# A change to a kernel

A Trainium2 kernel in raw Bass. Each change is traced through the code before it is run; then its result is given, and at the end why.

## The inputs

From the reference program:

~~~python
D_MODEL = 1024
BATCH = 1
SEQ = 128
DEPTH = 2
DEC_BATCH = 1
DEC_SEQ = 128
PAST_LEN = 128
GRID_W = 64
N_HEADS = 8
KV_HEADS = 2
GROUP = N_HEADS // KV_HEADS
HEAD_DIM = 64
ATTN_WIDTH = N_HEADS * HEAD_DIM
KV_WIDTH = KV_HEADS * HEAD_DIM
Q_BLOCK = 128
ROPE_THETA = 10000.0
GLA_HEADS = 4
GLA_DK = 64
GLA_DV = 128
GLA_KW = GLA_HEADS * GLA_DK
GLA_VW = GLA_HEADS * GLA_DV
GLA_RANK = 16
GLA_GATE_NORM = 16.0
GLA_CHUNK = 16
N_EXPERTS = 16
N_GROUPS = 4
EXPERTS_PER_GROUP = N_EXPERTS // N_GROUPS
TOP_K = 2
D_EXPERT = 512
NORM_EPS = 1e-6
IN_SPLIT_WIDTHS = (ATTN_WIDTH, KV_WIDTH, KV_WIDTH, GLA_KW, GLA_KW, GLA_VW, GLA_VW, GLA_RANK, GLA_RANK, D_MODEL, D_MODEL)
IN_WIDTH = ATTN_WIDTH + 2 * KV_WIDTH + 2 * GLA_KW + 2 * GLA_VW + 2 * GLA_RANK + 2 * D_MODEL
kernel_name = 'hybrid_diffusion_gqa_gla_groupmoe_step'
_drawn_inputs = setup_inputs
def setup_inputs(seed: int = 0) -> dict:
    key = jax.random.key(seed)
    ks = jax.random.split(key, 26)
    f32 = jnp.float32
    nrm = lambda k, shape, s=1.0: jax.random.normal(k, shape, f32) * s
    return {
        'x_prompt': nrm(ks[0], (BATCH, SEQ, D_MODEL)),
        'x_sample': nrm(ks[1], (DEC_BATCH, DEC_SEQ, D_MODEL)),
        'cache_k': nrm(ks[2], (DEC_BATCH, DEPTH, PAST_LEN, KV_HEADS, HEAD_DIM)),
        'cache_v': nrm(ks[3], (DEC_BATCH, DEPTH, PAST_LEN, KV_HEADS, HEAD_DIM)),
        'state_gla': nrm(ks[4], (DEC_BATCH, DEPTH, 2, GLA_HEADS, GLA_DK, GLA_DV)),
        'c': nrm(ks[5], (DEC_BATCH, D_MODEL)),
        'c_ctx': nrm(ks[6], (D_MODEL,)),
        'norm1': 1.0 + nrm(ks[7], (DEPTH, D_MODEL), 0.02),
        'norm2': 1.0 + nrm(ks[8], (DEPTH, D_MODEL), 0.02),
        'w_ada': nrm(ks[9], (DEPTH, D_MODEL, 6 * D_MODEL), 0.5 * D_MODEL ** -0.5),
        'b_ada': nrm(ks[10], (DEPTH, 6 * D_MODEL), 0.02),
        'w_in': nrm(ks[11], (DEPTH, D_MODEL, IN_WIDTH), D_MODEL ** -0.5),
        'q_norm': 1.0 + nrm(ks[12], (DEPTH, HEAD_DIM), 0.02),
        'k_norm': 1.0 + nrm(ks[13], (DEPTH, HEAD_DIM), 0.02),
        'gla_w2': nrm(ks[14], (DEPTH, 2, GLA_RANK, GLA_KW), GLA_RANK ** -0.5),
        'gla_b': nrm(ks[15], (DEPTH, 2, GLA_KW), 0.1),
        'gla_norm': 1.0 + nrm(ks[16], (DEPTH, GLA_DV), 0.02),
        'w_pa': nrm(ks[17], (DEPTH, ATTN_WIDTH, D_MODEL), ATTN_WIDTH ** -0.5),
        'w_pb': nrm(ks[18], (DEPTH, GLA_VW, D_MODEL), GLA_VW ** -0.5),
        'w_out': nrm(ks[19], (DEPTH, D_MODEL, D_MODEL), D_MODEL ** -0.5),
        'router_w': nrm(ks[20], (D_MODEL, N_EXPERTS), D_MODEL ** -0.5),
        'router_bias': nrm(ks[21], (N_EXPERTS,), 0.01),
        'w_gate': nrm(ks[22], (DEPTH, N_EXPERTS, D_MODEL, D_EXPERT), D_MODEL ** -0.5),
        'w_up': nrm(ks[23], (DEPTH, N_EXPERTS, D_MODEL, D_EXPERT), D_MODEL ** -0.5),
        'w_down': nrm(ks[24], (DEPTH, N_EXPERTS, D_EXPERT, D_MODEL), D_EXPERT ** -0.5),
    }
def setup_inputs(seed=0):
    import zlib
    import numpy as np
    out = dict(_drawn_inputs(seed))
    spreads = {}
    factors = {'q_norm': 7.451, 'k_norm': 2.742, 'cache_k': 8.0, 'cache_v': 8.0}
    for name, (base, spread) in spreads.items():
        noise = np.random.default_rng([zlib.crc32(name.encode()), seed]).standard_normal(out[name].shape)
        drawn = base * np.exp(spread * noise) if base else spread * noise
        out[name] = __import__('jax').numpy.asarray(drawn.astype(out[name].dtype))
    for name, factor in factors.items():
        out[name] = (out[name] * factor).astype(out[name].dtype)
    return out
~~~

## The kernel

This version passes the check below. Parts that the changes do not touch are left out, as marked.

~~~python
from contextlib import ExitStack
import numpy as np
import concourse.bass as bass
from concourse import mybir
F32 = mybir.dt.float32
I32 = mybir.dt.int32
ALU = mybir.AluOpType
ACT = mybir.ActivationFunctionType
AX = mybir.AxisListType.X
P = 128
T = 128
S = 2
NT = S * T
LAYERS = 2
D = 1024
KT = D // P
KH = KT // 2
HD = 64
# ... lines 19 to 24 left out
DK = 64
DV = 128
RANK = 16
NE = 16
NG = 4
# ... lines 30 to 41 left out
IN_UNITS = [(0, 512), (512, 512), (1024, 512), (1536, 288), (GQ0, 512)]
TM_CHUNKS = 2 * 4
LR_COPIES = 3
GATE_UNITS = [(GA0, 512), (GA0 + 512, 512), (GB0, 512), (GB0 + 512, 512)]
RING = 6
# ... lines 47 to 59 stand in the diff
LPARAMS = [("state", GH * DV), ("ck", P), ("cv", P), ("w2", 2 * GH * DK), ("qn", HD), ("kn", HD), ("gln", DV)]
def offsets(parts):
    at, out = 0, {}
    for name, n in parts:
# ... lines 64 to 66 left out
CO, CW = offsets(CONSTS)
C_LATE = CO["dec_f"][0]
PO, PW = offsets(PARAMS)
LO, LW = offsets(LPARAMS)
HOLE = ("none", 0)
def fill_list(l):
    gates = [("gate", c) for c in range(8)]
# ... lines 74 to 84 left out
def ada_before_experts(l):
    return ADA * (l + 1) if l + 1 < LAYERS else ADA * (l + 1) - 2
# ... lines 87 to 100 left out
ORDER = dense_order()
PLACE = {key: n for n, key in enumerate(ORDER)}
BEFORE = [PLACE[(w[0], "ada", w[1])] + 1 for w in (window(l)[-1] for l in range(LAYERS))]
def build(nc, xT, consts, params, lparams, w_ada, w_in, w_pa, w_pb, w_out, w_gate, w_up, w_down,
          yT, new_k, new_v, new_state):
    ctx = ExitStack()
    with ctx:
        def sb(name, shape, dt=F32):
            return ctx.enter_context(nc.sbuf_tensor(name, shape, dt))
        def sem(name):
            return ctx.enter_context(nc.semaphore(name))
        ring = sb("ring", [P, RING, UNIT])
        cst = sb("cst", [P, CW])
# ... lines 114 to 121 left out
        st = sb("st", [P, T])
# ... lines 123 to 125 left out
        adarow = sb("adarow", [P, 512])
        mod = sb("mod", [P, LAYERS, 48, S])
        modA = sb("modA", [P, 2, KT, S])
        cs = sb("cs", [P, KT, 32])
# ... lines 130 to 135 stand in the diff
        qe, ke = (mixer[:, la_cols + i * LV_COLS:la_cols + (i + 1) * LV_COLS].rearrange("p (v t) -> p v t", t=T)
                  for i in range(2))
        lpar = mixer[:, la_cols + 2 * LV_COLS:]
        ereg = more[:, 0, 0:2048].rearrange("p (a n) -> p a n", a=2)
# ... lines 140 to 143 left out
        def C(name):
            at, n = CO[name]
            return cst[:, at:at + n]
        def PR(name):
            at, n = PO[name]
            return par[:, at:at + n]
        def LP(name):
            at, n = LO[name]
            return lpar[:, at:at + n]
        ident, ones = C("ident"), C("ones")
# ... lines 154 to 163 left out
        tmf = tmq
        hg = tmf[:, 0:1024].rearrange("p (k n) -> p k n", k=KT)
        yy = tmf[:, 1024:2048]
        eg = tmf[:, 2048:2560].rearrange("p (a n) -> p a n", a=2)
# ... lines 168 to 180 stand in the diff
        moe_full = [[sem(f"moe_full{l}_{u}") for u in range(RING)] for l in range(LAYERS)]
        more_full = [[sem(f"more_full{l}_{u}") for u in MORE] for l in range(LAYERS)]
        cond_exp, cs_ready = sem("cond_exp"), sem("cs_ready")
        ada_rows, ada_copied, ada_cols, ada_mod = sem("ada_rows"), sem("ada_copied"), sem("ada_cols"), sem("ada_mod")
        sq_act, sq_dve, ssum, xr_ready = sem("sq_act"), sem("sq_dve"), sem("ssum"), sem("xr_ready")
        gain_ready = sem("gain_ready")
        var_ready, rsq_ready = sem("var_ready"), sem("rsq_ready")
        h_dve, h_act = sem("h_dve"), sem("h_act")
        proj, proj_copied, proj_lr, lr_copied = sem("proj"), sem("proj_copied"), sem("proj_lr"), sem("lr_copied")
        la_mm, la_min, la_ln, la_ready = sem("la_mm"), sem("la_min"), sem("la_ln"), sem("la_ready")
        gg_exp, gg_ready = sem("gg_exp"), sem("gg_ready")
        gqk_mm, gq_copied, gk_copied = sem("gqk_mm"), sem("gq_copied"), sem("gk_copied")
        k_normed, qk_ready = sem("k_normed"), sem("qk_ready")
        att_t, att_copied = sem("att_t"), sem("att_copied")
        scored, maxed, exped, normed = sem("scored"), sem("maxed"), sem("exped"), sem("normed")
        prob_t, prob_copied, att_o, att_o_copied = sem("prob_t"), sem("prob_copied"), sem("att_o"), sem("att_o_copied")
        gate_mm, gate_exp, gate_sig = sem("gate_mm"), sem("gate_exp"), sem("gate_sig")
        g_dec, g_exp, g_qz, g_kst = sem("g_dec"), sem("g_exp"), sem("g_qz"), sem("g_kst")
        g_qe, g_ke, g_lev, g_st, g_o, g_o_copied = (sem("g_qe"), sem("g_ke"), sem("g_lev"), sem("g_st"), sem("g_o"),
                                                    sem("g_o_copied"))
        g_kt, g_kt_copied, g_sf_copied = sem("g_kt"), sem("g_kt_copied"), sem("g_sf_copied")
        g_normed, g_nt, g_nt_copied = sem("g_normed"), sem("g_nt"), sem("g_nt_copied")
        pa_mm, pa_used, pb_mm, merged = sem("pa_mm"), sem("pa_used"), sem("pb_mm"), sem("merged")
        out_mm, x_mid, x_done = sem("out_mm"), sem("x_mid"), sem("x_done")
        r_rows, r_copied, r_sum = sem("r_rows"), sem("r_copied"), sem("r_sum")
        r_log, r_exp_in, h2_t, h2_copied = sem("r_log"), sem("r_exp_in"), sem("h2_t"), sem("h2_copied")
# ... lines 207 to 213 stand in the diff
        m_dn = [[sem(f"m_dn{l}_{half}") for half in range(2)] for l in range(LAYERS)]
        m_act, m_at, m_at_copied = per_layer("m_act"), per_layer("m_at"), per_layer("m_at_copied")
        m_dy, m_y, m_scat, m_x = per_layer("m_dy"), per_layer("m_y"), per_layer("m_scat"), per_layer("m_x")
        kv_out, st_out, y_out = sem("kv_out"), sem("st_out"), sem("y_out")
        dve_step, act_step, pool_step = sem("dve_step"), sem("act_step"), sem("pool_step")
        def unit_src(key):
            _, kind, n = key
            l = key[0]
            rows = lambda w: w.rearrange("(k p) n -> p k n", p=P)
            if kind == "ada":
                return rows(w_ada[l])[:, :, n * 512:(n + 1) * 512]
            if kind in ("in", "gates"):
                at, w = (IN_UNITS if kind == "in" else GATE_UNITS)[n]
# ... lines 227 to 251 left out
        def _(sp):
# ... lines 253 to 255 left out
            def expert_unit(l, pr, u, full, in_more=False):
                for j in range(2):
                    if u < 4:
                        kh, e = u // 2, u % 2
# ... lines 260 to 273 left out
            def pass_end(l, q):
# ... lines 275 to 277 left out
                with sp.Fori(MORE_PAIR + 2, PAIRS) as pr:
                    pair(l, pr, expert_use(l, q + pr))
            n = 0
            for l in range(LAYERS):
                while n < BEFORE[l]:
# ... lines 283 to 288 stand in the diff
                    n += 1
                    if n == RING:
                        sp.dma_start(cst[:, C_LATE:CW], consts[:, C_LATE:CW]).then_inc(in_d, 16)
                sp.wait_ge(merged, 4 * (l + 1))
# ... lines 293 to 295 left out
                sp.wait_ge(h2_t, 4 * (l + 1))
# ... lines 297 to 301 left out
                passes = sp.snap(sp.value_load(npass[0:1, l:l + 1], min_val=1, max_val=4))
# ... lines 303 to 316 left out
        def _(pe):
# ... lines 318 to 384 left out
            for l in range(LAYERS):
# ... lines 386 to 438 left out
                for s in range(S):
# ... lines 440 to 453 left out
                    for v in range(KVH):
# ... lines 455 to 459 left out
                        for g in range(G):
                            at = g * nk
# ... lines 462 to 480 left out
                        for g in range(G):
                            r = HD * (g % 2)
                            for j in range(nb):
                                val = (LP("cv") if j else tm[:, s, V0:VE])[:, v * HD:(v + 1) * HD]
                                mm = pe.matmul(ps[r:r + HD, 4, (g // 2) * T:(g // 2 + 1) * T], val,
                                               probt[:, (g * nb + j) * T:(g * nb + j + 1) * T],
                                               start=j == 0, stop=j == nb - 1)
# ... lines 488 to 494 stand in the diff
                    if i:
                        pe.wait_ge(g_exp, n)
                    last = ((512, 512, 0),) if s == 0 else ((512, 384, 0), (LV_COLS + T, T, 384))
                    for half, parts in enumerate((((0, 512, 0),), last)):
# ... lines 499 to 586 left out
                win = window(l)
# ... lines 588 to 606 left out
                        mm.then_inc(r_log, 1)
                ada_b(*win[1])
                for w in win[2:3]:
                    ada_a(*w)
# ... lines 611 to 647 stand in the diff
                        for e in range(2):
                            u = 2 * kh + e
                            if u not in MORE:
                                pe.wait_ge(moe_full[l][u], q * 32 + 32)
                            elif in_more:
                                pe.wait_ge(more_full[l][u], pss * 32 + 32)
# ... lines 654 to 660 stand in the diff
                                for e in range(2):
                                    r = e * SLOTS
                                    mm = pe.matmul(ps[r:r + SLOTS, half, :].rearrange("p (j n) -> p j n", j=2),
                                                   hg[:, k, r:r + SLOTS],
                                                   gu_unit(l, kh, e, in_more)[:, :, kk, half * 256:(half + 1) * 256],
                                                   start=k == 0, stop=k == KT - 1)
                            if kh:
# ... lines 668 to 675 stand in the diff
                            mm = pe.matmul(ps[r:r + SLOTS, 2 + n, :], at_[:, k, r:r + SLOTS],
# ... lines 677 to 691 stand in the diff
                            for k in range(2):
                                for n in range(2):
                                    mm = down(k, n)
                            mm.then_inc(m_dn[l][0], 1)
                        else:
# ... lines 697 to 727 stand in the diff
            def link(ins):
                steps[0] += 1
                ins.then_inc(act_step, 1)
                act.wait_ge(act_step, steps[0])
            def copy(out, in_, scale=1.0):
                return act.activation(out, in_, ACT.Copy, scale=scale)
# ... lines 734 to 739 left out
            def modulate(l, n):
                act.wait_ge(gain_ready, 2 * l + n + 1)
                for k in range(4, KT):
                    if k % 2 == 0:
                        act.wait_ge(xr_ready, 4 * (2 * l + n) + k - 3)
                    for s in range(S):
                        c = slice(s * T, (s + 1) * T)
                        ins = act.activation(h[:, k, c], h[:, k, c], ACT.Identity, bias=mod[:, l, 24 * n + k, s:s + 1],
# ... lines 748 to 781 left out
            for l in range(LAYERS):
# ... lines 783 to 821 left out
                for s in range(S):
# ... lines 823 to 830 left out
                    for v in range(KVH):
# ... lines 832 to 835 left out
                        for g in range(G):
                            at = g * nk
                            ins = act.activation(prob[:, at:at + nk], ps[:, at // 512, at % 512:at % 512 + nk], ACT.Exp,
# ... lines 839 to 903 left out
                copy(rrow, ps[:, 1, 0:NT]).then_inc(r_copied, 1)
                act.wait_ge(r_sum, l + 1)
                act.activation(rt[:, 1, :, :], rt[:, 1, :, :], ACT.Exp, scale=-1.0).then_inc(r_exp_in, 1)
                for b in range(4):
                    act.wait_ge(h2_t, 4 * l + b + 1)
                    copy(sgb[:, 2 * b:2 * b + 2, :], ps[:, 2 + b, :].rearrange("p (a n) -> p a n", a=2)).then_inc(h2_copied, 1)
# ... lines 910 to 930 stand in the diff
                        act.activation(eg[:, half, :], ps[:, half, 0:256], ACT.Sigmoid).then_inc(m_sig[l], 1)
                    for half in range(2):
                        act.wait_ge(m_at[l], q * 2 + 2 + half)
                        act.wait_ge(m_dn[l][half], q + 1)
# ... lines 935 to 954 stand in the diff
            def link(ins):
                steps[0] += 1
                ins.then_inc(dve_step, 1)
                dve.wait_ge(dve_step, steps[0])
            def rows(ap, shape):
                return ap.unsqueeze(1).to_broadcast(shape)
            def each(ap, shape):
                return ap.unsqueeze(len(shape) - 1).to_broadcast(shape)
            def inv_rms(work, n, src, step):
                v, y, t = work
                dve.tensor_scalar(v, src, 1.0 / n, EPS, ALU.mult, ALU.add).then_inc(var_ready, 1)
# ... lines 966 to 990 left out
            def norm_mod(l, n):
# ... lines 992 to 994 left out
                for k in range(4):
                    for s in range(S):
                        c = slice(s * T, (s + 1) * T)
                        ins = dve.tensor_scalar(h[:, k, c], h[:, k, c], modA[:, n, k, s:s + 1],
# ... lines 999 to 1030 left out
            for l in range(LAYERS):
# ... lines 1032 to 1061 left out
                dve.tensor_tensor(t1, v, rows(C("cos"), [P, 10, HD]), ALU.mult)
                for c in range(2):
                    ins = dve.tensor_tensor(t2[:, :, :, c, :], v5[:, :, :, 1 - c, :],
# ... lines 1065 to 1084 left out
                for hh in range(2):
                    for d in range(2):
                        ins = dve.tensor_copy(gqk[d * DK:(d + 1) * DK, 1, hh::2, :],
# ... lines 1088 to 1110 left out
                def gla_q(i):
# ... lines 1112 to 1118 left out
                    ins = dve.tensor_tensor(qe, qz, e[:, 0:LV_COLS].rearrange("p (v t) -> p v t", t=T), ALU.mult)
                    if i >= GH:
                        if i > GH:
                            dve.wait_ge(g_o, n)
                        ins = dve.tensor_tensor(qin[:, :], gqk[:, 0, hh, s * T:(s + 1) * T],
                                                e[:, LV_COLS:LV_COLS + T], ALU.mult)
                    ins.then_inc(g_qe, 1)
                def gla_mask(i):
# ... lines 1127 to 1134 stand in the diff
                        ins = dve.tensor_tensor(ps[:, 2 + a, :], ps[:, 2 + a, :], m[:, a, :], ALU.mult)
                    link(ins)
                    dve.tensor_reduce(st[:, :], ps[:, 2:4, :].rearrange("p a (v t) -> p t (a v)", v=4), AX,
                                      ALU.add).then_inc(g_st, 1)
# ... lines 1139 to 1169 left out
                for k in range(KT):
                    dve.wait_ge(out_mm, KT * l + k + 1)
                    for s in range(S):
                        c, at = slice(s * T, (s + 1) * T), (k // 4) * NT + s * T
                        ins = dve.scalar_tensor_tensor(x[:, k, c], ps[:, 4 + k % 4, at:at + T], mod[:, l, 16 + k, s:s + 1],
# ... lines 1175 to 1180 left out
                dve.tensor_reduce(rt[:, 1, :, :], ps[:, 1, NT:2 * NT].rearrange("p (s q n) -> p s n q", s=S, q=4)[:, :, 0:NE, :],
                                  AX, ALU.add).then_inc(r_sum, 1)
                dve.wait_ge(r_exp_in, l + 1)
                sel, score, biased, t3, t4 = (rt[:, i, :, :] for i in (0, 1, 2, 3, 4))
                one_over_one_plus(score)
                link(dve.tensor_tensor(biased, score, rows(PR("bias_r"), [P, S, NE]), ALU.add))
                bg = rt[:, 2, :, :].rearrange("p s (g e) -> p (s g) e", g=NG)
                pairs = rs[:, 96:144].rearrange("p (g n) -> p g n", n=6)
                dve.tensor_tensor(pairs[:, :, 0:3], bg[:, :, 0:3], bg[:, :, 1:4], ALU.add)
                dve.tensor_tensor(pairs[:, :, 3:5], bg[:, :, 0:2], bg[:, :, 2:4], ALU.add)
# ... lines 1191 to 1224 stand in the diff
                link(dve.tensor_tensor(gates, gates, each(sm[:, 8:10], [P, S, NE]), ALU.mult))
                for w in window(l)[2:]:
                    ada_bias(*w)
# ... lines 1228 to 1246 stand in the diff
                def activate(q):
                    for half in range(2):
                        dve.wait_ge(m_sig[l], q * 2 + 2 + half)
                        dve.wait_ge(m_at[l], q * 2 + 1)
                        gate, up, e = ps[:, half, 0:256], ps[:, half, 256:512], eg[:, half, :]
                        dve.tensor_tensor(e, e, gate, ALU.mult).then_inc(m_silu[l], 1)
                        dve.wait_ge(m_silu[l], q * 2 + 1 + half)
                        dve.tensor_tensor(aa[:, half, :], e, up, ALU.mult).then_inc(m_act[l], 1)
                def add_experts(q):
                    for f in range(4):
                        dve.wait_ge(m_scat[l], q * 4 + f + 2)
                        for j in range(2):
# ... lines 1259 to 1278 stand in the diff
        def _(pool):
            for l in range(LAYERS):
                if l:
                    pool.wait_ge(x_done, l)
                pool.dma_start(lpar, lparams[l]).then_inc(in_lp, 16)
                pool.wait_ge(k_normed, 2 * l + 1)
                pool.dma_start(new_k[l], tm[:, 0, K0:V0]).then_inc(kv_out, 16)
                pool.dma_start(new_v[l], tm[:, 0, V0:VE]).then_inc(kv_out, 16)
                def queries(i):
                    s, hh = i // GH, i % GH
# ... lines 1289 to 1295 stand in the diff
                    q = gqk[:, 0, hh, s * T:(s + 1) * T].unsqueeze(1).to_broadcast([P, LEVELS, T])
                    pool.tensor_tensor(qz, q, C("side").rearrange("p (v t) -> p v t", t=T), ALU.mult).then_inc(g_qz, 1)
                queries(0)
                for i in range(8):
# ... lines 1300 to 1317 left out
def shape_constants():
    c = np.zeros((P, CW), np.float32)
    def put(name, v):
        at, n = CO[name]
        c[:, at:at + n] = v
# ... lines 1323 to 1327 left out
    for v in range(LEVELS):
        half = P >> (v + 1)
# ... lines 1330 to 1333 left out
        m.append((u // (2 * half) == t // (2 * half)) & (u // half != t // half))
        q.append(right == (u < DK))
    put("dec_f", np.concatenate(f + [u > t, u <= t], 1))
    put("dec_b", np.concatenate(b + [u < t, u >= t], 1))
# ... lines 1338 to 1344 stand in the diff
    put("cos", np.concatenate([np.cos(row), np.cos(row), np.cos(col), np.cos(col)], 1))
    put("sin", np.concatenate([-np.sin(row), np.sin(row), -np.sin(col), np.sin(col)], 1))
    put("order_g", np.arange(NG, 0, -1)[None])
    put("order_e", np.arange(NE, 0, -1)[None])
    return c
def kernel(**inputs):
# ... lines 1351 to 1368 left out
    for l in range(L):
        def put(name, v, rows=P):
            at, n = LO[name]
            lparams[l, 0:rows, at:at + n] = v
# ... lines 1373 to 1375 left out
        at, n = LO["w2"]
# ... lines 1377 to 1400 left out
~~~

## The check

Each version is built for the chip and then run in the instruction-level simulator with its race detector on. The run must end, and the outputs must be finite and agree with the reference within bounds. A version can fail by a data race, a semaphore race, a deadlock, NaN or inf, wrong values, a read of memory that it has not written, or a refusal by the build. The simulator fills memory that was never written with NaN and refuses most reads of bytes that still belong to an earlier tile. The race detector takes semaphore waits and drains, with what follows from them, as order. Queue order serves between TensorE's matmuls and transposes, except in the row-tile case below; on another engine it does not order a compute instruction's write after an earlier compute instruction's read, whatever the distance. It also counts as data races, when nothing orders them, two engines on one PSUM bank and 32-partition quadrant, reads included; two matmuls from different row tiles of one tiling mode into one bank and quadrant; and two Pool instructions in which different Q7 cores both read or both write the same 16 partitions, the cores being counted from each operand's start partition. A wait on an engine's compute instruction covers its earlier compute instructions. Most reads of SBUF or PSUM bytes last written under another tensor's name are refused, padding included.

## Change 1, to the kernel above

~~~diff
--- before.py
+++ after.py
@@ -47,13 +47,15 @@
 UNIT = 4096
 ADA = 12
 SLOTS = 64
+ROWS = 2 * NT
+LAST_WINDOW = ROWS - SLOTS
 PAIRS = NE // 2
 MORE_PAIR = 4
 MORE = (0, 1, 2)
 LEVELS = 7
 LV_COLS = LEVELS * T
 D_W = LV_COLS + 2 * T
-CONSTS = [("ident", P), ("ones", P), ("before", P), ("slot", SLOTS), ("cos", HD), ("sin", HD), ("order_g", NG),
+CONSTS = [("ident", P), ("ones", P), ("before", P), ("slot", P), ("chunk", ROWS // P), ("cos", HD), ("sin", HD), ("order_g", NG),
           ("order_e", NE), ("dec_f", D_W), ("dec_b", D_W), ("mask", LV_COLS + T), ("side", LV_COLS)]
 PARAMS = [("cond", KT * S), ("b_ada", LAYERS * 48), ("norm1", LAYERS * KT), ("norm2", LAYERS * KT),
           ("bias_r", NE), ("w_r", KT * 32)]
@@ -130,6 +132,7 @@
         rs = sb("rs", [P, NT])
         sm = sb("sm", [P, 112])
         npass = sb("npass", [1, LAYERS], I32)
+        starts = sb("starts", [1, NE], I32)
         ps = ctx.enter_context(nc.psum_tensor("ps", [P, 8, 512], F32))
         la_cols = 2 * S * GH * DK
         la = mixer[:, 0:la_cols].rearrange("p (s n) -> p s n", s=S)
@@ -168,13 +171,21 @@
         aa = tmf[:, 2560:3072].rearrange("p (a n) -> p a n", a=2)
         at_ = tmf[:, 3072:3584].rearrange("p (a n) -> p a n", a=FT)
         gwt = tmf[:, 3584:3840]
-        gg = tmf[:, 3840:4096].rearrange("p (s n) -> p s n", s=S)
         gw = tmf[:, 4096:4352].rearrange("p (s n) -> p s n", s=S)
+        gg = tmf[:, 4352:4352 + S * ROWS].rearrange("p (s n) -> p s n", s=S)
+        hrows = cst[:, C_LATE:C_LATE + KT * ROWS].rearrange("p (k n) -> p k n", k=KT)
         h2tok = sgb[:, :, :].rearrange("p (s a) n -> p s (a n)", s=S)
         rrow = la[:, 0, 0:NT]
         rt = rs[:, 0:6 * S * NE].rearrange("p (a s e) -> p a s e", a=6, s=S)
         posm = st[:, 0:S * NE].rearrange("p (s e) -> p s e", s=S)
         gates = st[:, S * NE:2 * S * NE].rearrange("p (s e) -> p s e", s=S)
+        rowpos = st[:, 2 * S * NE:3 * S * NE].rearrange("p (s e) -> p s e", s=S)
+        base, window_at = st[:, 3 * S * NE:3 * S * NE + NE], st[:, 3 * S * NE + NE:4 * S * NE]
+        both = rs[:, 160:224].rearrange("p (a s e) -> p a s e", a=2, s=S)
+        before_e = rs[:, 224:240]
+        order_of = sm[:, 20:24].rearrange("p (a s) -> p a s", a=2)
+        token_rows = sm[:, 32:36]
+        chunk_rows = sm[:, 36:52].rearrange("p (c a s) -> p c a s", a=2, s=S)
         in_x, in_c, in_d, in_p, in_lp = sem("in_x"), sem("in_c"), sem("in_d"), sem("in_p"), sem("in_lp")
         dense_full = [sem(f"dense_full{u}") for u in range(RING)]
         m_silu, m_shift = [[sem(f"{n}{l}") for l in range(LAYERS)] for n in ("m_silu", "m_shift")]
@@ -207,7 +218,9 @@
         sel_ready, pos_mm, routed = sem("sel_ready"), sem("pos_mm"), sem("routed")
         def per_layer(name):
             return [sem(f"{name}{l}") for l in range(LAYERS)]
-        m_onehot, m_gather, m_hg = per_layer("m_onehot"), per_layer("m_gather"), per_layer("m_hg")
+        m_onehot, m_hg, m_starts = per_layer("m_onehot"), per_layer("m_hg"), per_layer("m_starts")
+        m_begun = per_layer("m_begun")
+        row_onehot, row_mm, row_copied = sem("row_onehot"), sem("row_mm"), sem("row_copied")
         m_gwt, m_gwt_copied, m_sig = per_layer("m_gwt"), per_layer("m_gwt_copied"), per_layer("m_sig")
         m_rows = per_layer("m_rows")
         m_gu = [[sem(f"m_gu{l}_{half}") for half in range(2)] for l in range(LAYERS)]
@@ -283,6 +296,9 @@
                     dst, _ = unit(ORDER[n])
                     if n >= RING:
                         sp.wait_ge(*used(n - RING))
+                    if l and ORDER[n] == (l, "gates", 0):
+                        sp.wait_ge(m_hg[l - 1], passes * (2 * PAIRS) + 1)
+                        sp.dma_start(cst[:, C_LATE:CW], consts[:, C_LATE:CW]).then_inc(in_d, 16)
                     if l and n - BEFORE[l - 1] < RING:
                         sp.wait_ge(*expert_use(l - 1, passes * PAIRS)[n - BEFORE[l - 1]])
                     sp.dma_start(dst, unit_src(ORDER[n])).then_inc(dense_full[n % RING], 16)
@@ -488,7 +504,7 @@
                         mm.then_inc(att_o, 1)
                 pe.wait_ge(att_o_copied, 4 * (l + 1))
                 pe.wait_ge(la_ready, 2 * (l + 1))
-                pe.wait_ge(in_d, 16)
+                pe.wait_ge(in_d, 16 * (l + 1))
                 def gla_in(i):
                     s, hh = i // GH, i % GH
                     n = 8 * l + i
@@ -611,37 +627,57 @@
                 pe.wait_ge(sel_ready, l + 1)
                 sel = rt[:, 0, :, :]
                 for s in range(S):
+                    pe.matmul(ps[:, 1, 64 + s * NE:64 + (s + 1) * NE], C("before"), sel[:, s, :], start=True, stop=False)
                     if s:
-                        pe.matmul(ps[:, 1, 64 + NE:64 + 2 * NE], ones, sel[:, 0, :], start=True, stop=False)
-                    pe.matmul(ps[:, 1, 64 + s * NE:64 + (s + 1) * NE], C("before"), sel[:, s, :], start=s == 0, stop=True)
+                        pe.matmul(ps[:, 1, 64 + NE:64 + 2 * NE], ones, sel[:, 0, :], start=False, stop=False)
+                    mm = pe.matmul(ps[:, 1, 64 + s * NE:64 + (s + 1) * NE], ones, before_e, start=False, stop=True)
+                mm.then_inc(pos_mm, 1)
+                pe.matmul(ps[:, 0, 96:96 + NE], ones, before_e, start=True, stop=True)
                 for s in range(S):
-                    mm = pe.matmul(ps[:, 1, 128:128 + NE], ones, sel[:, s, :], start=s == 0, stop=s == 1)
+                    mm = pe.matmul(ps[:, 0, 128:128 + NE], ones, sel[:, s, :], start=s == 0, stop=s == 1)
                 mm.then_inc(pos_mm, 1)
                 if win[2:]:
                     ada_b(*win[2])
                     ada_a(*win[3])
                     ada_b(*win[3])
                 pe.wait_ge(h2_copied, 4 * (l + 1))
+                pe.wait_ge(ada_mod, ada_before_experts(l) + len(win))
+                for c in range(ROWS // P):
+                    pe.wait_ge(row_onehot, (ROWS // P) * l + c + 1)
+                    for b in range(2):
+                        if c >= 2:
+                            pe.wait_ge(row_copied, 2 * ((ROWS // P) * l + c - 2) + b + 1)
+                        for j in range(4):
+                            k = 4 * b + j
+                            for s in range(S):
+                                mm = pe.matmul(ps[:, 2 + 2 * (c % 2) + b, j * P:(j + 1) * P], h2tok[:, s, k * P:(k + 1) * P],
+                                               gg[:, s, c * P:(c + 1) * P], start=s == 0, stop=s == 1)
+                        mm.then_inc(row_mm, 1)
+                pe.wait_ge(row_copied, 2 * (ROWS // P) * (l + 1))
                 pe.wait_ge(routed, l + 1)
                 passes = pe.snap(pe.value_load(npass[0:1, l:l + 1], min_val=1, max_val=4))
-                for s_ in (m_gather[l], m_gwt[l], m_rows[l], *m_gu[l], m_at[l], *m_dn[l], m_scat[l]):
+                for s_ in (m_gwt[l], m_rows[l], *m_gu[l], m_at[l], *m_dn[l], m_scat[l]):
                     pe.sem_inc(s_, 1)
-                pe.wait_ge(ada_mod, ada_before_experts(l) + len(win))
-                def gather(pss, pr, b):
-                    if b == 0:
-                        pe.wait_ge(m_onehot[l], pss * PAIRS + pr + 2)
-                    for j in range(4):
-                        for s in range(S):
-                            k = 4 * b + j
-                            mm = pe.matmul(ps[:, 4 + b, j * P:(j + 1) * P], h2tok[:, s, k * P:(k + 1) * P], gg[:, s, :],
-                                           start=s == 0, stop=s == 1)
-                    mm.then_inc(m_gather[l], 1)
                 def turn_gates(q):
+                    pe.wait_ge(m_onehot[l], q + 2)
+                    pe.wait_ge(m_x[l], q * 4)
                     pe.wait_ge(m_gwt_copied[l], q + 1)
                     for s in range(S):
                         mm = pe.transpose(ps[:, 7, s * P:(s + 1) * P], gw[:, s, :], ident)
                     mm.then_inc(m_gwt[l], 1)
-                def expert_pair(pss, pr, in_more=False, later=False, last=False):
+                def scatter(q):
+                    pe.wait_ge(m_gwt_copied[l], q + 2)
+                    for f in range(4):
+                        if f % 2 == 0:
+                            pe.wait_ge(m_y[l], q * 2 + 2 + f // 2)
+                        if f in (0, 3):
+                            pe.wait_ge(m_x[l], q * 4 + (2 if f else 1))
+                        for j in range(2):
+                            k = 2 * f + j
+                            mm = pe.matmul(ps[:, (4, 5, 7, 4)[f], j * NT:(j + 1) * NT], yy[:, k * P:(k + 1) * P], gwt,
+                                           start=True, stop=True)
+                        mm.then_inc(m_scat[l], 1)
+                def expert_pair(pss, pr, in_more=False, later=False, first=False):
                     q = pss * PAIRS + pr
                     pe.wait_ge(m_act[l], q * 2 + 1)
                     for kh in range(2):
@@ -654,7 +690,8 @@
                             else:
                                 loads = pr if later else pr + 1
                                 pe.wait_ge(moe_full[l][u], pss * (32 * (PAIRS - 1)) + loads * 32)
-                        pe.wait_ge(m_hg[l], q * 2 + 2 + kh)
+                        if kh == 0:
+                            pe.wait_ge(m_hg[l], q * 2 + 3)
                         for half in range(2):
                             for kk in range(KH):
                                 k = kh * KH + kk
@@ -668,8 +705,6 @@
                                 mm.then_inc(m_gu[l][half], 1)
                         if kh == 0:
                             mm.then_inc(m_rows[l], 1)
-                    pe.wait_ge(m_x[l], q * 4 + 1)
-                    pe.wait_ge(m_y[l], q * 2 + 1)
                     def down(k, n):
                         for e in range(2):
                             r = e * SLOTS
@@ -677,15 +712,19 @@
                                            down_unit(l, k // 2)[:, e, k % 2, n * 512:(n + 1) * 512],
                                            start=k == 0, stop=k == FT - 1)
                         return mm
-                    for half in range(2):
+                    def turn(half):
                         pe.wait_ge(m_act[l], q * 2 + 2 + half)
                         pe.wait_ge(m_at_copied[l], q * 2 + 1 + half)
                         for j in range(2):
                             mm = pe.transpose(ps[:, 6, (2 * half + j) * P:(2 * half + j + 1) * P],
                                               aa[:, half, j * P:(j + 1) * P], ident)
                         mm.then_inc(m_at[l], 1)
-                        if not last:
-                            gather(pss, pr + 1, half)
+                    turn(0)
+                    if not first:
+                        scatter(q - 1)
+                    turn(1)
+                    pe.wait_ge(m_y[l], q * 2 + 1)
+                    for half in range(2):
                         pe.wait_ge(m_at_copied[l], q * 2 + 2 + half)
                         pe.wait_ge(moe_full[l][4 + half], q * 32 + 32)
                         if half == 0:
@@ -697,31 +736,15 @@
                             for n in range(2):
                                 down(2, n)
                                 down(3, n).then_inc((m_dy[l], m_dn[l][1])[n], 1)
-                    if not last:
-                        turn_gates(q + 1)
-                        pe.wait_ge(m_hg[l], q * 2 + 5)
-                    pe.wait_ge(m_gwt_copied[l], q + 2)
-                    for f in range(4):
-                        if f % 2 == 0:
-                            pe.wait_ge(m_y[l], q * 2 + 2 + f // 2)
-                        if f >= 2:
-                            pe.wait_ge(m_x[l], q * 4 + f)
-                        for j in range(2):
-                            k = 2 * f + j
-                            mm = pe.matmul(ps[:, 4 + f % 2, j * NT:(j + 1) * NT], yy[:, k * P:(k + 1) * P], gwt,
-                                           start=True, stop=True)
-                        mm.then_inc(m_scat[l], 1)
+                    turn_gates(q)
                 with pe.Fori(0, passes) as pss:
-                    pe.wait_ge(m_x[l], pss * (PAIRS * 4) + 1)
-                    for b in range(2):
-                        gather(pss, 0, b)
-                    turn_gates(pss * PAIRS)
-                    with pe.Fori(0, MORE_PAIR) as pr:
+                    expert_pair(pss, 0, first=True)
+                    with pe.Fori(1, MORE_PAIR) as pr:
                         expert_pair(pss, pr)
                     expert_pair(pss, MORE_PAIR, in_more=True)
-                    with pe.Fori(MORE_PAIR + 1, PAIRS - 1) as pr:
+                    with pe.Fori(MORE_PAIR + 1, PAIRS) as pr:
                         expert_pair(pss, pr, later=True)
-                    expert_pair(pss, PAIRS - 1, later=True, last=True)
+                    scatter(pss * PAIRS + (PAIRS - 1))
         @block.scalar
         def _(act):
             steps = [0]
@@ -910,21 +933,28 @@
                 for w in window(l)[2:]:
                     ada_copy(*w)
                 act.wait_ge(kv_out, 32 * (l + 1))
+                for c in range(ROWS // P):
+                    for b in range(2):
+                        act.wait_ge(row_mm, 2 * ((ROWS // P) * l + c) + b + 1)
+                        copy(hrows[:, 4 * b:4 * b + 4, c * P:(c + 1) * P],
+                             ps[:, 2 + 2 * (c % 2) + b, :].rearrange("p (a n) -> p a n", a=4)).then_inc(row_copied, 1)
+                act.wait_ge(row_copied, 2 * (ROWS // P) * (l + 1))
                 act.wait_ge(routed, l + 1)
                 passes = act.snap(act.value_load(npass[0:1, l:l + 1], min_val=1, max_val=4))
                 for s_ in (m_hg, m_gwt_copied, m_sig, m_at_copied, m_y):
                     act.sem_inc(s_[l], 1)
                 act.preload_act_table(ACT.Sigmoid)
-                def gathered(q, b):
-                    act.wait_ge(m_gather[l], q * 2 + 2 + b)
-                    if b == 0:
-                        act.wait_ge(m_gu[l][1], q + 1)
-                    copy(hg[:, 4 * b:4 * b + 4, :], ps[:, 4 + b, :].rearrange("p (a n) -> p a n", a=4)).then_inc(m_hg[l], 1)
+                def windows(q, pr):
+                    at = [act.value_load(starts[0:1, bass.ds(pr * 2 + e, 1)], min_val=0, max_val=LAST_WINDOW)
+                          for e in range(2)]
+                    act.wait_ge(m_gu[l][1], q + 1)
+                    for e in range(2):
+                        copy(hg[:, :, e * SLOTS:(e + 1) * SLOTS], hrows[:, :, bass.ds(at[e], SLOTS)]).then_inc(m_hg[l], 1)
                 def turned_gates(q):
                     act.wait_ge(m_gwt[l], q + 2)
                     act.wait_ge(m_scat[l], q * 4 + 1)
                     copy(gwt, ps[:, 7, 0:NT]).then_inc(m_gwt_copied[l], 1)
-                def expert_pair(q, last):
+                def expert_pair(q, pr, last):
                     for half in range(2):
                         act.wait_ge(m_gu[l][half], q + 2)
                         act.wait_ge(m_act[l], q * 2 + 1)
@@ -935,20 +965,19 @@
                         copy(at_[:, 2 * half:2 * half + 2, :],
                              ps[:, 6, half * 256:(half + 1) * 256].rearrange("p (a n) -> p a n", a=2)
                              ).then_inc(m_at_copied[l], 1)
-                        if not last:
-                            gathered(q + 1, half)
+                        if half == 0 and not last:
+                            windows(q + 1, pr + 1)
                     for n in range(2):
                         act.wait_ge(*((m_dy[l], q + 1), (m_dn[l][1], q + 2))[n])
                         copy(yy[:, n * 512:(n + 1) * 512], ps[:, 2 + n, :]).then_inc(m_y[l], 1)
-                    if not last:
-                        turned_gates(q + 1)
+                    turned_gates(q)
                 with act.Fori(0, passes) as pss:
-                    for b in range(2):
-                        gathered(pss * PAIRS, b)
-                    turned_gates(pss * PAIRS)
+                    act.wait_ge(m_starts[l], pss + 1)
+                    act.sem_inc(m_begun[l], 1)
+                    windows(pss * PAIRS, 0)
                     with act.Fori(0, PAIRS - 1) as pr:
-                        expert_pair(pss * PAIRS + pr, False)
-                    expert_pair(pss * PAIRS + (PAIRS - 1), True)
+                        expert_pair(pss * PAIRS + pr, pr, False)
+                    expert_pair(pss * PAIRS + (PAIRS - 1), PAIRS - 1, True)
         @block.vector
         def _(dve):
             steps = [0]
@@ -1127,8 +1156,8 @@
                     n = 8 * l + i
                     if i:
                         dve.wait_ge(g_o, n)
-                    if n == 0:
-                        dve.wait_ge(in_d, 16)
+                    if i == 0:
+                        dve.wait_ge(in_d, 16 * (l + 1))
                     m = C("mask").rearrange("p (a n) -> p a n", a=2)
                     for a in range(2):
                         dve.wait_ge(g_lev, 2 * n + a + 1)
@@ -1191,34 +1220,65 @@
                 link(dve.tensor_tensor(pairs[:, :, 5:6], bg[:, :, 0:1], bg[:, :, 3:4], ALU.add))
                 gs = sm[:, 0:8].rearrange("p (s g) -> p s g", s=S)
                 link(dve.tensor_reduce(sm[:, 0:8], pairs, AX, ALU.max))
-                def first_max(vals, flags, n, order):
+                def first_max(vals, flags, n, order, found=sm[:, 8:10]):
                     link(dve.tensor_reduce(sm[:, 8:10], vals, AX, ALU.max))
                     link(dve.tensor_tensor(flags, vals, each(sm[:, 8:10], [P, S, n]), ALU.is_equal))
                     link(dve.tensor_tensor(flags, flags, rows(order, [P, S, n]), ALU.mult))
-                    link(dve.tensor_reduce(sm[:, 8:10], flags, AX, ALU.max))
-                    link(dve.tensor_tensor(flags, flags, each(sm[:, 8:10], [P, S, n]), ALU.is_equal))
+                    link(dve.tensor_reduce(found, flags, AX, ALU.max))
+                    link(dve.tensor_tensor(flags, flags, each(found, [P, S, n]), ALU.is_equal))
                 gf = sm[:, 10:18].rearrange("p (s g) -> p s g", s=S)
                 first_max(gs, gf, NG, C("order_g"))
                 link(dve.tensor_tensor(bg, bg, each(sm[:, 10:18], [P, S * NG, EPG]), ALU.mult))
                 link(dve.tensor_scalar(sm[:, 10:18], sm[:, 10:18], -1.0, -NEG, ALU.add, ALU.mult))
                 link(dve.tensor_tensor(bg, bg, each(sm[:, 10:18], [P, S * NG, EPG]), ALU.add))
-                first_max(biased, t3, NE, C("order_e"))
+                first_max(biased, t3, NE, C("order_e"), order_of[:, 0, :])
                 link(dve.tensor_scalar(t4, t3, NEG, None, ALU.mult))
                 link(dve.tensor_tensor(biased, biased, t4, ALU.add))
-                first_max(biased, t4, NE, C("order_e"))
-                dve.tensor_tensor(sel, t3, t4, ALU.add).then_inc(sel_ready, 1)
+                first_max(biased, t4, NE, C("order_e"), order_of[:, 1, :])
+                dve.tensor_tensor(sel, t3, t4, ALU.add)
+                link(dve.tensor_tensor(both, C("order_e").unsqueeze(1).unsqueeze(1).to_broadcast([P, 2, S, NE]),
+                                       each(order_of, [P, 2, S, NE]), ALU.is_lt))
+                dve.tensor_reduce(before_e, rs[:, 160:224].rearrange("p (a e) -> p e a", e=NE), AX,
+                                  ALU.add).then_inc(sel_ready, 1)
                 ada_bias(*window(l)[1])
                 dve.wait_ge(sel_ready, l + 1)
-                dve.wait_ge(pos_mm, l + 1)
-                link(dve.tensor_reduce(sm[:, 8:9], ps[:, 1, 128:128 + NE], AX, ALU.max))
+                dve.wait_ge(pos_mm, 2 * l + 1)
+                at_rows = ps[:, 1, 64:64 + 2 * NE].rearrange("p (s e) -> p s e", s=S)
+                link(dve.tensor_tensor(both, rt[:, 3:5, :, :], at_rows.unsqueeze(1).to_broadcast([P, 2, S, NE]), ALU.mult))
+                link(dve.tensor_reduce(token_rows.rearrange("p (a s) -> p a s", a=2), both, AX, ALU.add))
+                link(dve.tensor_tensor(chunk_rows, token_rows.rearrange("p (a s) -> p a s", a=2).unsqueeze(1)
+                                       .to_broadcast([P, ROWS // P, 2, S]),
+                                       C("chunk").unsqueeze(2).unsqueeze(2).to_broadcast([P, ROWS // P, 2, S]), ALU.subtract))
+                dve.wait_ge(kv_out, 32 * (l + 1))
+                def row_onehots(c):
+                    for s in range(S):
+                        g = gg[:, s, c * P:(c + 1) * P]
+                        ins = dve.tensor_scalar(g, C("slot"), chunk_rows[:, c, 0, s:s + 1], None, ALU.is_equal)
+                    link(ins)
+                    for s in range(S):
+                        g = gg[:, s, c * P:(c + 1) * P]
+                        ins = dve.scalar_tensor_tensor(g, C("slot"), chunk_rows[:, c, 1, s:s + 1], g, ALU.is_equal, ALU.add)
+                    ins.then_inc(row_onehot, 1)
+                row_onehots(0)
+                dve.wait_ge(pos_mm, 2 * l + 2)
+                link(dve.tensor_reduce(sm[:, 8:9], ps[:, 0, 128:128 + NE], AX, ALU.max))
                 for j in range(3):
                     ins = dve.tensor_scalar(sm[:, 9 + j:10 + j], sm[:, 8:9], float(SLOTS * (j + 1)), None, ALU.is_gt)
                 link(ins)
                 link(dve.tensor_reduce(sm[:, 12:13], sm[:, 9:12], AX, ALU.add))
                 link(dve.tensor_scalar(sm[:, 12:13], sm[:, 12:13], 1.0, None, ALU.add))
                 dve.tensor_copy(npass[0:1, l:l + 1], sm[0:1, 12:13]).then_inc(routed, 1)
-                link(dve.scalar_tensor_tensor(posm, ps[:, 1, 64:64 + 2 * NE].rearrange("p (s e) -> p s e", s=S), 1.0,
-                                              sel, ALU.add, ALU.mult))
+                row_onehots(1)
+                dve.tensor_copy(rowpos, at_rows)
+                dve.tensor_copy(base, ps[:, 0, 96:96 + NE])
+                link(dve.tensor_scalar(window_at, ps[:, 0, 96:96 + NE], float(LAST_WINDOW), None, ALU.min))
+                dve.tensor_copy(starts[0:1, :], window_at[0:1, :]).then_inc(m_starts[l], 1)
+                row_onehots(2)
+                row_onehots(3)
+                def places():
+                    link(dve.tensor_tensor(posm, rowpos, rows(window_at, [P, S, NE]), ALU.subtract))
+                    link(dve.scalar_tensor_tensor(posm, posm, 1.0, sel, ALU.add, ALU.mult))
+                places()
                 link(dve.tensor_tensor(gates, score, sel, ALU.mult))
                 link(dve.tensor_reduce(sm[:, 8:10], gates, AX, ALU.add))
                 link(dve.reciprocal(sm[:, 8:10], sm[:, 8:10]))
@@ -1228,19 +1288,15 @@
                 dve.wait_ge(ada_mod, ada_before_experts(l) + len(window(l)))
                 for s_ in (m_onehot, m_act, m_x):
                     dve.sem_inc(s_[l], 1)
-                def onehots(pr, gathered):
-                    if gathered is not None:
-                        dve.wait_ge(m_gather[l], gathered * 2 + 1)
-                        dve.wait_ge(m_gwt[l], gathered + 1)
+                def onehots(pr, q):
+                    if q is not None:
+                        dve.wait_ge(m_gwt[l], q + 1)
                     for s in range(S):
                         for e in range(2):
-                            at = posm[:, s, bass.ds(pr * 2 + e, 1)]
-                            c = slice(e * SLOTS, (e + 1) * SLOTS)
-                            dve.tensor_scalar(gg[:, s, c], C("slot"), at, None, ALU.is_equal)
-                            ins = dve.tensor_scalar(gw[:, s, c], C("slot"), at, gates[:, s, bass.ds(pr * 2 + e, 1)],
-                                                    ALU.is_equal, ALU.mult)
+                            dve_at = posm[:, s, bass.ds(pr * 2 + e, 1)]
+                            ins = dve.tensor_scalar(gw[:, s, e * SLOTS:(e + 1) * SLOTS], C("slot")[:, 0:SLOTS], dve_at,
+                                                    gates[:, s, bass.ds(pr * 2 + e, 1)], ALU.is_equal, ALU.mult)
                     ins.then_inc(m_onehot[l], 1)
-                dve.wait_ge(kv_out, 32 * (l + 1))
                 onehots(0, None)
                 dve.wait_ge(routed, l + 1)
                 passes = dve.snap(dve.value_load(npass[0:1, l:l + 1], min_val=1, max_val=4))
@@ -1259,20 +1315,38 @@
                             for s in range(S):
                                 k, c = 2 * f + j, slice(s * T, (s + 1) * T)
                                 ins = dve.scalar_tensor_tensor(
-                                    x[:, k, c], ps[:, 4 + f % 2, j * NT + s * T:j * NT + (s + 1) * T],
+                                    x[:, k, c], ps[:, (4, 5, 7, 4)[f], j * NT + s * T:j * NT + (s + 1) * T],
                                     mod[:, l, 40 + k, s:s + 1], x[:, k, c], ALU.mult, ALU.add)
                         ins.then_inc(m_x[l], 1)
+                def next_windows(pss):
+                    done = [0]
+                    def shift(ins):
+                        done[0] += 1
+                        ins.then_inc(m_shift[l], 1)
+                        dve.wait_ge(m_shift[l], pss * 6 + done[0])
+                    dve.wait_ge(m_hg[l], pss * (2 * PAIRS) + (2 * PAIRS + 1))
+                    shift(dve.tensor_scalar(base, base, float(SLOTS), None, ALU.add))
+                    shift(dve.tensor_scalar(window_at, base, float(LAST_WINDOW), None, ALU.min))
+                    dve.tensor_copy(starts[0:1, :], window_at[0:1, :]).then_inc(m_starts[l], 1)
+                    shift(dve.tensor_tensor(posm, rowpos, rows(window_at, [P, S, NE]), ALU.subtract))
+                    shift(dve.scalar_tensor_tensor(posm, posm, 1.0, sel, ALU.add, ALU.mult))
+                    shift(dve.tensor_tensor(both[:, 0, :, :], rowpos, rows(base, [P, S, NE]), ALU.is_ge))
+                    shift(dve.tensor_tensor(posm, posm, both[:, 0, :, :], ALU.mult))
                 with dve.Fori(0, passes) as pss:
-                    with dve.Fori(0, PAIRS - 1) as pr:
+                    first = pss * PAIRS
+                    activate(first)
+                    onehots(1, first + 1)
+                    with dve.Fori(1, PAIRS - 1) as pr:
                         q = pss * PAIRS + pr
+                        activate(q)
+                        add_experts(q - 1)
                         onehots(pr + 1, q + 1)
-                        activate(q)
-                        add_experts(q)
-                    dve.tensor_scalar(posm, posm, -float(SLOTS), None, ALU.add).then_inc(m_shift[l], 1)
-                    dve.wait_ge(m_shift[l], pss + 1)
-                    onehots(0, pss * PAIRS + PAIRS)
-                    activate(pss * PAIRS + (PAIRS - 1))
-                    add_experts(pss * PAIRS + (PAIRS - 1))
+                    last = pss * PAIRS + (PAIRS - 1)
+                    activate(last)
+                    add_experts(last - 1)
+                    next_windows(pss)
+                    onehots(0, last + 1)
+                    add_experts(last)
                 dve.wait_ge(m_x[l], passes * (4 * PAIRS) + 1)
                 dve.memset(sm[:, 0:1], 0.0).then_inc(x_done, 1)
         @block.gpsimd
@@ -1289,7 +1363,7 @@
                     if i == 0:
                         pool.wait_ge(gq_copied, l + 1)
                         pool.wait_ge(gk_copied, l + 1)
-                        pool.wait_ge(in_d, 16)
+                        pool.wait_ge(in_d, 16 * (l + 1))
                         pool.wait_ge(scored, 4 * (l + 1))
                     else:
                         pool.wait_ge(g_qe, 8 * l + i)
@@ -1338,7 +1412,8 @@
     put("mask", np.concatenate(m + [u == t], 1))
     put("side", np.concatenate(q, 1))
     put("before", u < t)
-    put("slot", np.arange(1, SLOTS + 1)[None])
+    put("slot", np.arange(1, P + 1)[None])
+    put("chunk", np.arange(0, ROWS, P)[None] - 1)
     inv = (np.float32(ROPE_THETA) ** (-np.arange(0, HD // 2, 2, dtype=np.float32) / np.float32(HD // 2))).astype(np.float32)
     row = (np.arange(T) // int(GRID_W)).astype(np.float32)[:, None] * inv
     col = (np.arange(T) % int(GRID_W)).astype(np.float32)[:, None] * inv
~~~

### Trace

1. The diff, in order.
   - Constants: `slot` becomes 128 wide, `chunk` (4 columns) is new, ROWS=512, LAST_WINDOW=448.
   - `starts` is an int32 tensor. `gg` moves to tmf 4352:5376. `hrows` overlays the late constants. `rowpos`, `base` and `window_at` lie in st; `both` and `before_e` in rs; `order_of`, `token_rows` and `chunk_rows` in sm.
   - Semaphores: m_gather goes; m_starts, m_begun, row_onehot, row_mm and row_copied come.
   - SP reloads the late constants before unit (1,"gates",0). The in_d waits become 16*(l+1).
   - PE: position sums in banks 1 and 0, row gather in banks 2-5, scatter delayed by one pair, banks (4,5,7,4).
   - ACT: copies rows to `hrows`, then windows to `hg`, and turns gates at the end of the pair.
   - DVE: ranks, row one-hots, window starts, `next_windows`, reordered loop. Pool: one in_d wait.

2. Sizes. `hrows` takes 8*512=4096 columns. The late constants hold 1152+1152+1024+896=4224, so it fits and never reaches `slot` or `order_e`. st: 32+32+32+16+16=128=T. rs: `both` 160:224 and `before_e` 224:240 fit in 256. `both` covers rt index 5, which no printed line reads here. sm: 20:24, 32:36 and 36:52 do not cross 0:18. The width of `tmq`, which must reach 5376, is left out.

3. Do the ranks make a permutation? `order_of` holds 16-e of each choice. `is_lt` marks experts above the choice, and `before_e` adds over two choices and two samples. `ones` times `before_e` is then each expert's base. Position = earlier tokens in the sample (`before`), plus sample 0 for s=1, plus base: 0..511. `chunk` holds 128c-1, so `chunk_rows` is row-128c+1, matched against slots 1..128. Each of the 512 rows gets one token. The values are right.

4. PSUM groups. Bank 1, s=0: start, then `ones`/`before_e` with start False and stop. s=1 starts only after that group ended; the Trainium skill's PSUM page says a starting matmul clears bits and not data, so the s=0 sum stays. Bank 0's 96 and 128 groups are likewise sequential.

5. Can PE write a bank that DVE reads? DVE reads bank 1 after pos_mm 2l+1 while PE writes bank 0, another bank. DVE reads bank 0 after 2l+2, while PE may run `ada_b(*win[2])`, `ada_a(*win[3])`. DVE's `ada_bias(*window(l)[1])` may also overlap the bank-0 matmuls. The banks of the ada helpers are left out; this stays open and cannot be charged.

6. Same-engine order on DVE. `sel` is unlinked, but the later reduce carries sel_ready and DVE waits for it. `rowpos` and `base` are followed by a linked `window_at`. `starts` reads `window_at`, and `row_onehots(2)` links before `places()`. The two passes of `row_onehots` are linked between. `scalar_tensor_tensor` takes slot, a [P,1] scalar and g, all SBUF, which is legal. `both` takes one PSUM input only.

7. Row gather. c=0 writes banks 2,3 after h2_copied; c=1 banks 4,5; c=2 (l=0) waits row_copied >= 1 and 2, ACT's copies of c=0; c=3 waits 3 and 4. ACT increments in the same order. Bank 0 and 1 are next written by pair 0; PE first waits row_copied 8, which needs row_onehot(3), issued after DVE's bank 0 and 1 reads and inside a chain of links. Closed.

8. Are the overlaid constants still being read when `hrows` is written? `copy(hrows...)` follows row_mm, which follows DVE's row_onehot, which follows the mask use. PE's dec matmuls are earlier on its queue, and Pool's `side` read is behind g_qz, consumed in the GLA work before that. The reload waits m_hg[0] >= 16*passes+1: every window copy is done. Consumers in layer 1 wait in_d 32: PE, `gla_mask` at i==0, Pool. SP issues this DMA before the gates load, not behind GLA work visible here; the ORDER lines are left out.

9. Windows on ACT. m_starts is 1 from routing, and pass 0 waits 1. q=0 waits m_gu[1] >= 1 (the initial increment), q=1 waits 2, so `hg` is free. Two m_hg increments per pair: PE waits 3 for q=0, 5 for q=1, 17 for q=7. All match. `next_windows` waits m_hg 17 in pass 0, so every value_load of `starts` is past. Starts lie in 0..448.

10. Clamped windows. A base of 480 reads rows 448..511, with posm = rowpos-448+1, still within 1..64. A second pass with a clamped window could count rows twice; `both` = rowpos >= base masks those. Six `shift` calls match `pss * 6`.

11. Loop by hand. Pair 0: PE gu, turn(0), turn(1), down, turn_gates(0): m_onehot 2 (met by onehots(0)), m_x 0. DVE: activate(0), onehots(1) waits m_gwt 2, given by turn_gates(0). ACT's turned_gates(0) waits m_gwt 2, m_scat 1 (initial).
    Pair 1: PE turn(0), scatter(0): m_gwt_copied 2, m_y 2 and 3, m_x 1 then, for f=3, 2. DVE does activate(1), needing only sigmoids and m_at 3, then add_experts(0), so f=3's wait is met. PE then turn(1); ACT was between its halves. turn_gates(1) waits m_x 4: adds f=0,1,2 are done, so bank 7 is free while f=3 sits in bank 4. No cycle.
    Pair 7: add_experts(6), next_windows, onehots(0) waits m_gwt 9 from turn_gates(7), whose m_x 28 is met; then scatter(7) and add_experts(7).

12. Is `yy` overwritten before scatter(q-1) reads it? ACT's copy waits m_dy of pair q, whose matmul PE issues after that scatter; PE matmuls complete in order. Bank 7 at f=2: `m_gwt_copied q+2` covers ACT's read. `gwt` rewritten for q waits m_scat q*4+1, all of scatter(q-1). Banks 2,3: `pe.wait_ge(m_y[l], q * 2 + 1)` remains before down. `gw` is rewritten after m_gwt. Each closed by its line.

13. Second pass: first=8, onehots(0) already gave m_onehot 10, which turn_gates(8) needs. Its m_x 32 is met by add_experts(7) f=0..2. m_starts 2 was given by `next_windows`. `m_begun` is incremented and waited by nobody; harmless. posm's write follows shift waits, which cover the earlier one-hot reads.

14. Weighing. No printed line leads to a fault. The riskiest new access is the overlay of `hrows` on the constants, closed by the m_hg wait before the reload and the 16*(l+1) waits. What remains open is bank 0 against the hidden ada helpers, and the hidden width of `tmq`. The forecast is a pass; a bank conflict in bank 0 would be the likeliest failure.

Verdict before the run: it passes the check (chance of passing: 70 in 100).

### Result

The version passed the check.

## Why change 1 passed

A near version failed with a data race:

~~~text
PsumBankConflict: PSUM bank conflict (core 0): DVE READ(ps) and the earlier PE WRITE(ps) both use PSUM bank 1, partitions 0-31, and nothing orders them: the earlier instruction is PE instruction #795 and engine DVE is only synchronized with PE instructions through #792.
Prior Instruction I-1835 :  PE Matmult out=[dt.float32@ps_set+640:[[4096, 128], [1, 16]]] in=[dt.float32@rs_set+16:[[256, 128], [1, 16]], dt.float32@cst_set+128:[[4888, 128], [1, 128]]] start_tensor_calc=False stop_tensor_calc=True tile_size=(128, 128) tile_position=(0, 0)  update:S[pos_mm]++1
[cut]
~~~

From that version to this one:

~~~diff
--- before.py
+++ after.py
@@ -633,7 +633,7 @@
                     mm = pe.matmul(ps[:, 1, 64 + s * NE:64 + (s + 1) * NE], ones, before_e, start=False, stop=True)
                 mm.then_inc(pos_mm, 1)
-                pe.matmul(ps[:, 1, 96:96 + NE], ones, before_e, start=True, stop=True)
+                pe.matmul(ps[:, 0, 96:96 + NE], ones, before_e, start=True, stop=True)
                 for s in range(S):
-                    mm = pe.matmul(ps[:, 1, 128:128 + NE], ones, sel[:, s, :], start=s == 0, stop=s == 1)
+                    mm = pe.matmul(ps[:, 0, 128:128 + NE], ones, sel[:, s, :], start=s == 0, stop=s == 1)
                 mm.then_inc(pos_mm, 1)
                 if win[2:]:
@@ -1262,5 +1262,5 @@
                 row_onehots(0)
                 dve.wait_ge(pos_mm, 2 * l + 2)
-                link(dve.tensor_reduce(sm[:, 8:9], ps[:, 1, 128:128 + NE], AX, ALU.max))
+                link(dve.tensor_reduce(sm[:, 8:9], ps[:, 0, 128:128 + NE], AX, ALU.max))
                 for j in range(3):
                     ins = dve.tensor_scalar(sm[:, 9 + j:10 + j], sm[:, 8:9], float(SLOTS * (j + 1)), None, ALU.is_gt)
@@ -1271,6 +1271,6 @@
                 row_onehots(1)
                 dve.tensor_copy(rowpos, at_rows)
-                dve.tensor_copy(base, ps[:, 1, 96:96 + NE])
-                link(dve.tensor_scalar(window_at, ps[:, 1, 96:96 + NE], float(LAST_WINDOW), None, ALU.min))
+                dve.tensor_copy(base, ps[:, 0, 96:96 + NE])
+                link(dve.tensor_scalar(window_at, ps[:, 0, 96:96 + NE], float(LAST_WINDOW), None, ALU.min))
                 dve.tensor_copy(starts[0:1, :], window_at[0:1, :]).then_inc(m_starts[l], 1)
                 row_onehots(2)
~~~

The place where this could most easily have broken is the split `pos_mm`. DVE wakes at `dve.wait_ge(pos_mm, 2 * l + 1)` and reads `at_rows`, bank 1 columns 64 to 95. PE is meanwhile still issuing the `before_e` and per-expert count matmuls that lead to the second increment. Writing those to `ps[:, 0, 96:96 + NE]` and `ps[:, 0, 128:128 + NE]` keeps them off the bank being read.

In the near version both targets were in bank 1. The message's PE #795 writes `ps_set+640`, which is bank 1 column 128, with `start_tensor_calc=False` and a `pos_mm` increment: the s=1 count matmul. DVE was synchronized only through #792, likely the matmul with the first increment. The DVE read is not named; likely it is the `both` multiply on `at_rows`. The columns are disjoint, but order goes by bank and quadrant.

That rule is in the message, and the Trainium skill's PSUM page agrees: TensorE writing against a VectorE read in one bank and quadrant collides even at disjoint columns. The later reads of bank 0 follow `dve.wait_ge(pos_mm, 2 * l + 2)`. The later copy of `at_rows` comes before `row_onehots(2)`, and pair 0 cannot rewrite bank 1 until all `row_copied` counts are in.

The trace in hindsight. Step 5 decided it: DVE reads bank 1 after the first increment "while PE writes bank 0, another bank", which is exactly the change that separates the two versions.

Step 11 says activate(1) is "needing only sigmoids and m_at 3"; `activate` also waits on `m_silu`, which its own preceding multiply increments, so the conclusion stands. The other counts recompute: `hrows` 4096 of 4224 columns, `m_hg` 3, 5 and 17, six shifts, `m_x` 28 and 32.

Steps 5 and 7 rest on left-out ada helper lines for bank 0 and 1, step 2 on the unseen width of `tmq`, and step 8 on ORDER. The pass settles those for the simulator's check; a run on the chip is not run.

To carry over. When one semaphore signal is split so that a VectorE read of PSUM starts earlier, check that the matmuls still to come before the second signal write another bank (or quadrant), since disjoint columns do not separate them.
